# A change to a kernel

A Trainium2 kernel in raw Bass. Each change is traced through the code before it is run; then its result is given, and at the end why.

## The inputs

From the reference program:

~~~python
D_MODEL = 1024
BATCH = 1
SEQ = 512
DEPTH = 2
N_MIXERS = 2
D_FF = 2816
EPS = 1e-6
A_HEADS = 4
A_DK = 128
A_DV = 256
A_QK = A_HEADS * A_DK
A_V = A_HEADS * A_DV
A_CONV = 4
A_CHUNK = 64
A_PROJ = 2 * A_QK + 2 * A_V + 2 * A_HEADS
B_HEADS = 4
B_DH = 128
B_DV = 2 * B_DH
B_QK = B_HEADS * 2 * B_DH
B_V = B_HEADS * B_DV
B_PROJ = 2 * B_QK + B_V
ROPE_THETA = 500000.0
ROPE_DIM = B_DH // 4
Q_BLOCK = 128
N_A = (DEPTH + 1) // 2
N_B = DEPTH // 2
kernel_name = "hybrid_mlstm_diffattn_macaron_adaln"
_drawn_inputs = setup_inputs
def setup_inputs(seed: int = 0) -> dict:
    key = jax.random.key(seed)
    ks = jax.random.split(key, 24)
    f32 = jnp.float32
    def nrm(k, shape, scale):
        return jax.random.normal(k, shape, f32) * scale
    x = nrm(ks[0], (BATCH, SEQ, D_MODEL), 1.0)
    c = nrm(ks[1], (BATCH, D_MODEL), 1.0)
    offs = jax.random.randint(ks[2], (BATCH, 1), 0, 1024, dtype=jnp.int32)
    positions = (offs + jnp.arange(SEQ, dtype=jnp.int32)[None, :]).astype(jnp.int32)
    ada_w = nrm(ks[3], (DEPTH, D_MODEL, 9 * D_MODEL), 0.3 * D_MODEL ** -0.5)
    ada_base = jnp.zeros((DEPTH, 3, 3, D_MODEL), f32).at[:, :, 2, :].set(1.0)
    ada_b = (ada_base + nrm(ks[4], (DEPTH, 3, 3, D_MODEL), 0.02)).reshape(DEPTH, 9 * D_MODEL)
    norm_g = 1.0 + nrm(ks[5], (DEPTH, 3, D_MODEL), 0.02)
    ffn_w13 = nrm(ks[6], (DEPTH, 2, D_MODEL, 2 * D_FF), D_MODEL ** -0.5)
    ffn_w2 = nrm(ks[7], (DEPTH, 2, D_FF, D_MODEL), D_FF ** -0.5)
    a_w_in = nrm(ks[8], (N_A, D_MODEL, A_PROJ), D_MODEL ** -0.5)
    a_conv_w = nrm(ks[9], (N_A, A_CONV, 2 * A_QK), A_CONV ** -0.5)
    a_conv_b = nrm(ks[10], (N_A, 2 * A_QK), 0.02)
    i_bias = nrm(ks[11], (N_A, A_HEADS), 0.1)
    f_bias = jnp.linspace(3.0, 6.0, A_HEADS, dtype=f32)[None, :] + nrm(ks[12], (N_A, A_HEADS), 0.1)
    a_b_if = jnp.concatenate([i_bias, f_bias], axis=-1)
    a_norm_g = 1.0 + nrm(ks[13], (N_A, A_V), 0.02)
    a_w_out = nrm(ks[14], (N_A, A_V, D_MODEL), A_V ** -0.5)
    b_w_in = nrm(ks[15], (N_B, D_MODEL, B_PROJ), D_MODEL ** -0.5)
    b_lam = nrm(ks[16], (N_B, 4, B_DH), 0.1)
    b_norm_g = 1.0 + nrm(ks[17], (N_B, B_DV), 0.02)
    b_w_out = nrm(ks[18], (N_B, B_V, D_MODEL), B_V ** -0.5)
    final_g = 1.0 + nrm(ks[19], (D_MODEL,), 0.02)
    return {"x": x, "c": c, "positions": positions, "ada_w": ada_w, "ada_b": ada_b,
            "norm_g": norm_g, "ffn_w13": ffn_w13, "ffn_w2": ffn_w2,
            "a_w_in": a_w_in, "a_conv_w": a_conv_w, "a_conv_b": a_conv_b, "a_b_if": a_b_if,
            "a_norm_g": a_norm_g, "a_w_out": a_w_out,
            "b_w_in": b_w_in, "b_lam": b_lam, "b_norm_g": b_norm_g, "b_w_out": b_w_out,
            "final_g": final_g}
def setup_inputs(seed=0):
    import zlib
    import numpy as np
    out = dict(_drawn_inputs(seed))
    spreads = {}
    factors = {'a_conv_b': 8.0, 'a_norm_g': 12.773, 'b_norm_g': 23.937, 'final_g': 7.907}
    for name, (base, spread) in spreads.items():
        noise = np.random.default_rng([zlib.crc32(name.encode()), seed]).standard_normal(out[name].shape)
        drawn = base * np.exp(spread * noise) if base else spread * noise
        out[name] = __import__('jax').numpy.asarray(drawn.astype(out[name].dtype))
    for name, factor in factors.items():
        out[name] = (out[name] * factor).astype(out[name].dtype)
    return out
~~~

## The kernel

This version passes the check below. Parts that the changes do not touch are left out, as marked.

~~~python
import math
from contextlib import ExitStack
import numpy as np
import concourse.bass as bass
from concourse import mybir
F32 = mybir.dt.float32
F32R = mybir.dt.float32r
I32 = mybir.dt.int32
ALU = mybir.AluOpType
ACT = mybir.ActivationFunctionType
AX = mybir.AxisListType
P = 128
D = 1024
S = 512
FF = 2816
KT = D // P
FT = FF // P
ST = S // P
HEADS = 4
# ... lines 20 to 23 left out
LAYERS = 2
SUBS = 3 * LAYERS
# ... lines 26 to 72 left out
O_B_OUT = more_uses(O_B, 2 * HEADS, 2 * HEADS)
O_F3 = more_uses(O_B_OUT, 1, 1)
O_FFN = (O_F0, O_F1, O_F2, O_F3)
N_FFN = (0, 2, 3, 5)
SQUARES = (KT + 1, KT + 4, KT + 1, KT + 1, KT + 4, KT + 1)
SQ_BASE = tuple(sum(SQUARES[:r]) for r in range(SUBS))
ADD_BASE = tuple(SQ_BASE[r] + r for r in range(SUBS))
Q_F0 = 0
Q_A = Q_F0 + KT
# ... lines 82 to 84 left out
Q_B = Q_F2 + 2 * KT
Q_B_OUT = Q_B + 2 * KT
Q_F3 = Q_B_OUT + KT
Q_RESULT = Q_F3 + 2 * KT
Q_IN = (Q_F0, Q_A, Q_F1, Q_F2, Q_B, Q_F3, Q_RESULT)
HALVES = tuple(SQ_BASE[r] - KT * r for r in range(SUBS))
QK_TILE = tuple(8 * (r % 4 // 2) + 2 * (r // 4) + r % 2 for r in range(16))
H2 = S // 2
# ... lines 93 to 99 stand in the diff
COLS = {}
_n = 0
for _name, _w in (("ada_b", SLICES * KT), ("norm_g", SUBS * KT), ("final_g", KT),
# ... lines 103 to 115 left out
def build_trunk(nc, x_rows, c_row, cols, gate_bias, rope_rows, positions, ada, w13, w2, wa, wb, out):
    ctx = ExitStack()
    with ctx:
        def sem(name):
            return ctx.enter_context(nc.semaphore(name))
# ... lines 121 to 129 left out
        h_hi = place("h_hi", [P, KT, S], F32R)
        h_lo = place("h_lo", [P, KT, S], F32R)
# ... lines 132 to 134 left out
        mod = at("mod", [P, KT, S], F32, arena_home + 8192)
        w_hi = [place(f"w_hi{i}", [P, 1024], F32R) for i in range(SLOTS)]
        w_lo = [place(f"w_lo{i}", [P, 1024], F32R) for i in range(SLOTS)]
        buf = [place(f"buf{i}", [P, S]) for i in range(2)]
# ... lines 139 to 146 left out
        region = top[0]
        g_hi = place("g_hi", [P, FT, S], F32R)
        g_lo = place("g_lo", [P, FT, S], F32R)
        region_end = top[0]
        col = place("col", [P, N_COLS])
        ada_v = place("ada_v", [P, SLICES, KT])
# ... lines 153 to 158 left out
        scale_col = place("scale_col", [P, KT])
        gate_col = place("gate_col", [P, KT])
        ones = place("ones", [P, P])
# ... lines 162 to 183 left out
        def carve(parts, start, end):
            made = []
            for name, shape in parts:
                made.append(at(name, shape, F32, start))
                start += int(np.prod(shape[1:])) * 4
            assert start <= end, (parts, start - end)
            return made
        early_ada, x_tok, raw2, raw3 = carve(
            [("early_ada", [P, KT, EARLY, 1024]), ("x_tok", [P, ST, D]), ("raw2", [P, 1024]), ("raw3", [P, 1024])],
            region, region_end)
        early_raw = (raw2, raw3)
        ada_early = carve([("ada_early0", [P, 1024]), ("ada_early1", [P, 1024])], region + 65536, region_end)
        T1, T3, T2, T4 = range(4)
        t_home = ((x_home + 8192, x_home + 12288), (sq_home, sq_home + 4096), (x_home, x_home + 4096),
                  (ada_region, ada_region + 4096))
# ... lines 199 to 207 stand in the diff
        a_wt = carve([("a_wt0", [P, 1280]), ("a_wt1", [P, 1280])], ada_region, region)
        y_home = (ada_region, region + 16384)
        y_hi = [at(f"y_hi{i}", [P, S], F32R, y_home[i]) for i in range(2)]
        y_lo = [at(f"y_lo{i}", [P, S], F32R, y_home[i] + 2048) for i in range(2)]
        b_qk, b_v, b_o, b_at0, b_at1, b_rot, b_tmp = carve(
            [("b_qk", [P, 16, S]), ("b_v", [P, ST, 1024]), ("b_o", [P, 8, S]),
             ("b_at0", [P, ST, S]), ("b_at1", [P, ST, S]),
             ("b_rot", [ROPE_DIM, S]), ("b_tmp", [ROPE_DIM, S])], region, region_end)
        b_at = (b_at0, b_at1)
        b_p0, b_p1 = carve([("b_p0", [P, 2, S]), ("b_p1", [P, 2, S])], ada_region, region)
        b_p = (b_p0, b_p1)
        b_cos, b_sin, trig_a, trig_b = carve(
# ... lines 220 to 224 left out
        stats = ctx.enter_context(nc.psum_tensor("stats", [P, 2, S], F32))
        stat, aux = stats[:, 0, :], stats[:, 1, :]
# ... lines 227 to 242 left out
        src_ready = sem("src_ready")
        act_hi_ready = sem("act_hi_ready")
        act_lo_ready = sem("act_lo_ready")
        g_hi_ready = sem("g_hi_ready")
        g_lo_ready = sem("g_lo_ready")
        full_ready = sem("full_ready")
# ... lines 249 to 297 left out
        neg_m_loaded = sem("neg_m_loaded")
        exp_m_loaded = sem("exp_m_loaded")
        diag_ready = sem("diag_ready")
# ... lines 301 to 306 stand in the diff
        a_sq_ready = sem("a_sq_ready")
        a_pair_ready = sem("a_pair_ready")
        a_ss_done = sem("a_ss_done")
# ... lines 310 to 331 left out
        stored = sem("stored")
# ... lines 333 to 335 left out
        def read_out(eng, T, n):
            eng.wait_ge(acc_free[n % 4], T[n % 4] + n // 4 + 1)
        OPENING, EVEN = (0, 0, 2, 5, 8), (0, 2, 4, 6, 8)
        def tiles_of(tiles, n, cuts):
            return tiles[cuts[n]:cuts[n + 1]]
        def right_sum(t):
# ... lines 342 to 348 stand in the diff
        def ada_place(sl, k):
            if sl in PLAIN_SLICES:
                return (sl - EARLY) * KT + k
# ... lines 352 to 357 left out
        def tok(half):
            return slice(half * H2, (half + 1) * H2)
        def head_bank(h, d):
            return outp[:, d, :] if h == HEADS - 1 else (stat, aux)[d][:, :]
        def mean_bank(half):
            return aux[:, 0:H2] if half == 0 else stat[:, H2:S]
# ... lines 364 to 379 left out
        def _(sp):
            def load_unit(u, src, n=1024, after=None):
                base, more = u
                if 2 <= base < 4:
                    sp.dma_start(early_raw[base - 2][:, :], src).then_inc(early_raw_loaded[base - 2], 16)
                    return
                if base in (4, 5):
                    sp.wait_ge(lo_ready, base - 4 + 1)
                elif after is not None:
                    sp.wait_ge(lo_ready, after)
                elif base > 5:
                    sp.wait_ge(lo_ready, base + more - RAWS + 1)
                sp.dma_start(raw[base % RAWS][:, 0:n], src).then_inc(raw_loaded[base % RAWS], 16)
            def load_ada(sl, k):
                a = ada_place(sl, k)
                if a >= 4:
                    sp.wait_ge(ada_used, a - 3)
                elif a >= 2:
                    sp.wait_ge(x_turned, KT)
                    sp.wait_ge(x_tok_summed, ST)
# ... lines 400 to 406 left out
            def ffn_fast(p):
                B, W, n = U_FAST[p], W_FFN[p], N_FFN[p]
                def store_x(half):
                    sp.wait_ge(src_ready, Q_IN[n] + KT * (half + 1 if p else 1))
                    sp.dma_start(x_copy[:, :, tok(half)], x[:, :, tok(half)]).then_inc(x_stored, 16)
                def load_pair(j):
                    for part, buffer in enumerate(fast_raw(j)):
                        if j == 0:
                            sp.wait_ge(lo_ready, B - (B - 1 - buffer) % RAWS)
                        elif j == 1:
                            sp.wait_ge(t_lo_ready, 4 * (p + 1))
                        else:
                            sp.wait_ge(lo_ready, B + FAST_SLOTS * (j - 2) + 3)
                        sp.dma_start(raw[buffer], w13[p * N13 + 2 * (PLAIN[p] + j) + part])\
                          .then_inc(raw_loaded[buffer], 16)
                if p == 0:
# ... lines 423 to 429 stand in the diff
                            store_x(1)
                    for m in range(2 * PLAIN[p] - 4, 2 * PLAIN[p]):
                        load13(p, m)
# ... lines 433 to 445 left out
                sp.wait_ge(unit_done, W)
                sp.dma_start(x[:, :, :], x_copy).then_inc(x_loaded, 16)
                if p == 2:
                    sp.wait_ge(product_made, FAST_BEFORE[p] + FAST[p])
                    sp.dma_start(pos_i[:, :], positions.broadcast_to([ROPE_DIM, S])).then_inc(pos_loaded, 16)
# ... lines 451 to 460 left out
            sp.dma_start(col[:, :], cols).then_inc(col_loaded, 16)
# ... lines 462 to 464 left out
            for k in range(KT):
                if k < 4:
                    load13(0, k)
                sp.dma_start(early_ada[:, k, :, :], ada[k:k + KT + 1:KT].rearrange("u p n -> p u n"))\
                  .then_inc(early_loaded[k], 16)
            ffn_fast(0)
            def spread_row(n, row, dst, ready, loaded):
                sp.wait_ge(ready, 1)
                sp.dma_start(row_copy[n], rows[:, row, :]).then_inc(row_stored, 16)
                sp.wait_ge(row_stored, 16 * (n + 1))
                sp.dma_start(dst[:, :, :], row_copy[n].unsqueeze(0).broadcast_to([P, HEADS, S])).then_inc(loaded, 16)
            for u in range(UNITS_A):
                load_unit((U_A + u, 0), wa[u])
                if u == 14:
                    spread_row(0, 4, neg_m, m_rows_ready, neg_m_loaded)
                if u == 18:
                    spread_row(1, 6, exp_m, em_row_ready, exp_m_loaded)
            sp.wait_ge(av_done, HEADS)
            sp.dma_start(cond[:, :], c_row.broadcast_to([P, D])).then_inc(c_loaded, 16)
            ffn_fast(1)
            ffn_fast(2)
            with sp.Fori(0, UNITS_B // 4) as i:
                for k in range(4):
# ... lines 488 to 498 stand in the diff
            pool.memset(mask_st[:, :], 0.0).then_inc(pool_step, 1)
            pool.memset(mask_ts[:, :], 0.0).then_inc(pool_step, 1)
            pool.memset(ones[:, :], 1.0).then_inc(pool_consts, 1)
# ... lines 502 to 522 left out
        def _(pe):
# ... lines 524 to 538 left out
            def first_group(U, T, n):
# ... lines 540 to 545 left out
                for half in range(2):
                    together = 3 if half else 2
                    for k in range(KT):
                        pe.wait_ge(act_lo_ready, Q_IN[n] + 8 * half + k + 1)
# ... lines 550 to 562 left out
            def out_product(U, T, q, s, k, early=()):
                pe.wait_ge(act_lo_ready, q + k + 1)
# ... lines 565 to 599 left out
            def opening_group():
                def product(s, k):
# ... lines 602 to 604 left out
                    pe.wait_ge(act_lo_ready, k + 1)
# ... lines 606 to 625 left out
            def seven_products(p, j, more=0):
                B, F, T = U_FAST[p] + FAST_SLOTS * j, FAST_BEFORE[p], T_FFN[p]
# ... lines 628 to 668 left out
            def ffn(p):
                U, T, W = U_FFN[p], T_FFN[p], W_FFN[p]
# ... lines 671 to 728 left out
            def mixer_a():
                U, T = U_A, T_A
# ... lines 731 to 734 left out
                unit(U + 8, 0, aux[:, :])
                v_half(U + 9, T, 8)
                pe.wait_ge(m_rows_ready, 1)
                for j in range(ST):
                    last = pe.transpose(stat[:, 4 * j:4 * j + 4], rows[:, 2, j * P:(j + 1) * P],
                                        ident[0:HEADS, 0:HEADS])
                last.then_inc(u_turned, 1)
                v_half(U + 13, T, 12)
                def o_tile(t):
# ... lines 744 to 747 left out
                    unit(U + 17 + t, 0, stat[:, :])
                def scores(h):
                    for j in range(ST):
                        take_acc(T, 16 + 4 * h + j)
# ... lines 752 to 767 stand in the diff
                                             start=j == 0, stop=j == ST - 1)
                    last.then_inc(av_done, 1)
                def head_sum(h, bank):
                    pe.wait_ge(a_pair_ready, h + 1)
                    for j in range(ST):
                        last = pe.matmul(bank[:, ST * h + j:ST * h + j + 1],
                                         a_qk[:, h, j * P:(j + 1) * P], ones[:, 0:1], start=True, stop=True)
                    last.then_inc(a_ss_done, 1)
                def spread_inverse(h, bank):
                    pe.wait_ge(a_inv_ready, h + 1)
                    pe.matmul(bank, ones[:, :], neg_m[:, h, :], start=True, stop=True)\
# ... lines 779 to 802 left out
                pe.wait_ge(den_read, 4)
# ... lines 804 to 823 left out
            def mixer_b():
                U, T = U_B, T_B
# ... lines 826 to 916 left out
            pe.matmul(aux[:, 0:2], ones[:, :], lam_mul[:, :], start=True, stop=True).then_inc(lam_sum_done, 1)
# ... lines 918 to 931 left out
            pe.matmul(aux[:, :], ones[:, :], rstd[:, :], start=True, stop=True).then_inc(rstd_spread, 2)
# ... lines 933 to 939 left out
        def _(act):
# ... lines 941 to 950 left out
            def split_high(q, k, t=slice(0, S), bias=None, dst=None):
                act.wait_ge(src_ready, q + 1)
                if bias is None:
                    ins = act.activation(h_hi[:, k, t] if dst is None else dst, buf[k % 2][:, t], ACT.Copy)
                else:
                    ins = act.activation(h_hi[:, k, t], modulated_home(q, k)[:, t], ACT.Identity,
                                         bias=bias[:, k:k + 1])
                ins.then_inc(act_hi_ready, 1)
# ... lines 959 to 962 left out
            def norm(n, U, last_square, mixer=False):
# ... lines 964 to 977 left out
                for k in range(KT):
                    split_high(Q_IN[n] + KT + k, k, tok(1), ada_v[:, 3 * n, :])
# ... lines 980 to 982 left out
            def gate_of(p, f):
# ... lines 984 to 987 left out
                act.activation(buf[j][:, :], acc[:, 2 * j, :], ACT.Silu).then_inc(acc_free[2 * j], 1)
            def product_high(p, f):
                j = f % 2
                act.wait_ge(acc_free[2 * j + 1], T_FFN[p][2 * j + 1] + f // 2 + 1)
                act.activation(g_hi[:, f, :], buf[j][:, :], ACT.Copy).then_inc(g_hi_ready, 1)
            def fast_pairs(p):
# ... lines 994 to 1000 stand in the diff
                    t = (T1, T3, T2, T4)[i]
                    act.wait_ge(t_summed, 4 * p + i + 1)
                    if t in (T1, T2):
# ... lines 1004 to 1023 left out
                def fast_gate(j):
                    act.wait_ge(unit_done, B + FAST_SLOTS * (j + 1))
                    act.wait_ge(g_lo_ready, FT * p + PLAIN[p] + j - 1)
                    act.activation(buf[j % 2][:, :].rearrange("p (a s) -> p a s", a=2), gate_halves(j), ACT.Silu)\
                       .then_inc(gate_made, 1)
                def fast_high(j):
                    act.wait_ge(product_made, F + j + 1)
                    act.activation(g_hi[:, PLAIN[p] + j, :], buf[j % 2][:, :], ACT.Copy).then_inc(g_hi_ready, 1)
                U = U_FFN[p] + 2 * c
                high_part(U + 4)
# ... lines 1034 to 1046 stand in the diff
                gate_of(p, c + 2)
                for n in range(2):
                    factor_high(0, n)
# ... lines 1050 to 1115 left out
            def mixer_a():
                U, T = U_A, T_A
                for t in range(8):
                    high_part(U + t + 4)
                    read_out(act, T, t)
                    act.activation(a_qk[:, t, :], buf[t % 2][:, :], ACT.Silu).then_inc(a_qk_ready, 1)
# ... lines 1122 to 1127 left out
                act.activation(rows[:, 6, :], rows[:, 5, :], ACT.Ln, bias=1.0).then_inc(f_log_ready, 1)
                def o_gate(t):
                    act.wait_ge(unit_done, U + 17 + t + 1)
                    act.activation(a_o[:, t, :], stat[:, :], ACT.Tanh, scale=0.5).then_inc(a_o_ready, 1)
                def decays(h):
                    act.wait_ge(diag_ready, h + 1)
                    if h >= 2:
                        act.wait_ge(av_done, h - 1)
                    for j in range(ST):
                        u = u_col[:, 4 * j + h:4 * j + h + 1]
                        o = WT_OFF[j]
                        ins = act.activation(a_wt[h % 2][:, o:o + P], buf[h % 2][:, j * P:(j + 1) * P],
                                             ACT.Exp, bias=u)
                        if j < ST - 1:
                            ins = act.activation(a_wt[h % 2][:, o + P:o + S - j * P],
                                                 neg_m[:, h, (j + 1) * P:S], ACT.Exp, bias=u)
                    ins.then_inc(decay_ready, 1)
# ... lines 1145 to 1154 left out
                def keep_factor(h, bank):
                    act.wait_ge(a_inv_spread, h + 1)
                    act.activation(exp_m[:, h, :], bank, ACT.Copy).then_inc(a_factor_ready, 1)
# ... lines 1158 to 1186 left out
                act.wait_ge(av_done, 4)
# ... lines 1188 to 1209 left out
            def mixer_b():
                U, T = U_B, T_B
# ... lines 1212 to 1234 left out
                def exps(n):
# ... lines 1236 to 1240 left out
                    for c in range(2):
                        act.activation(b_p[n % 2][:, c, 0:(i + 1) * P], acc[:, 2 + c, 0:(i + 1) * P], ACT.Exp,
                                       bias=neg_max[:, n % 2, c:c + 1], accum_out=row_sum[:, n % 2, c:c + 1])\
# ... lines 1244 to 1261 left out
                def keep_factor(h):
                    act.wait_ge(b_inv_spread, h + 1)
                    act.activation(b_qk[:, 9 + 2 * h, :], aux[:, :], ACT.Copy).then_inc(b_factor_ready, 1)
# ... lines 1265 to 1318 left out
            def scale_column(k):
                act.wait_ge(scale_summed, k + 1)
                act.activation(scale_col[:, k:k + 1], early_sum[:, 1, k:k + 1], ACT.Identity,
                               scale=col[:, COLS["norm_g"] + k:COLS["norm_g"] + k + 1],
                               bias=gate_col[:, k:k + 1]).then_inc(scale_made, 1)
            def shift_column(k):
                if k in POOL_SHIFTS:
                    n = POOL_SHIFTS.index(k) + 1
# ... lines 1327 to 1330 left out
                else:
                    act.wait_ge(shift_summed, k + 1 - sum(n < k for n in POOL_SHIFTS))
                act.activation(ada_v[:, 0, k:k + 1], early_sum[:, 0, k:k + 1], ACT.Identity,
                               bias=col[:, COLS["ada_b"] + k:COLS["ada_b"] + k + 1]).then_inc(shift_made, 1)
# ... lines 1335 to 1344 stand in the diff
            act.wait_ge(col_loaded, 16)
            act.wait_ge(early_bias, 1)
            scale_column(0)
# ... lines 1348 to 1368 left out
        def _(dve):
            chain = [0]
            def link(ins):
                chain[0] += 1
                ins.then_inc(dve_step, 1)
                dve.wait_ge(dve_step, chain[0])
# ... lines 1375 to 1381 left out
            def lows(q, bias, make, t=slice(0, S)):
                def low(k):
                    dve.wait_ge(act_hi_ready, q + k + 1)
                    hi = h_hi[:, k, t].bitcast(F32)
                    if bias is None:
                        ins = dve.tensor_tensor(h_lo[:, k, t], buf[k % 2][:, t], hi, ALU.subtract)
                    else:
                        ins = dve.scalar_tensor_tensor(out=h_lo[:, k, t], in0=modulated_home(q, k)[:, t],
                                                       scalar=bias[:, k:k + 1], in1=hi,
                                                       op0=ALU.add, op1=ALU.subtract)
# ... lines 1392 to 1399 stand in the diff
            def inverse_rms(n, half):
                dve.wait_ge(std_ready, 2 * n + half + 1)
                dve.reciprocal(rstd[:, tok(half)], rstd[:, tok(half)]).then_inc(rstd_ready, 1)
            def norm(n, U, update=None, add=None, mixer=False):
                dve.wait_ge(ada_ready, 3 * n + 2 - EARLY)
                dve.scalar_tensor_tensor(out=scale_col[:, :], in0=ada_v[:, 3 * n + 1, :], scalar=1.0,
                                         in1=colv("norm_g", n * KT, KT), op0=ALU.add, op1=ALU.mult)\
                   .then_inc(scale_ready, 1)
                def between(k):
# ... lines 1409 to 1412 left out
                    if k == 4:
                        add(4)
                        update(5)
                    if k == 5:
                        add(5)
# ... lines 1418 to 1423 left out
                def modulated(k, half):
# ... lines 1425 to 1430 left out
                    dve.scalar_tensor_tensor(out=modulated_home(Q_IN[n], k)[:, tok(half)], in0=x[:, k, tok(half)],
                                             scalar=scale_col[:, k:k + 1], in1=rstd[:, tok(half)],
                                             op0=ALU.mult, op1=ALU.mult).then_inc(src_ready, 1)
# ... lines 1434 to 1463 left out
            def add_square(r, i, t, more=0):
                dve.wait_ge(sq_done, SQ_BASE[r] + i + 1 + more)
                dve.wait_ge(sq_added, ADD_BASE[r] + i + 1 + more)
                dve.tensor_tensor(sumsq[:, t], sumsq[:, t], sq[:, t], ALU.add).then_inc(sq_added, 1)
            def ada_tile(src, by, total, done):
                dve.tensor_tensor_reduce(out=src, in0=src, in1=by, scale=1.0, scalar=0.0,
                                         op0=ALU.mult, op1=ALU.add, accum_out=total).then_inc(done, 1)
# ... lines 1471 to 1504 left out
            def fast_pairs(p):
                B, W, F, c = U_FAST[p], W_FFN[p], FAST_BEFORE[p], PLAIN[p] - 4
                U = U_FFN[p] + 2 * c
                def right_sum_of(i):
# ... lines 1509 to 1511 left out
                    dve.wait_ge(full_ready, KT * p + (KT if i else KT // 2))
# ... lines 1513 to 1515 left out
                def right_low(i):
# ... lines 1517 to 1519 left out
                    if t == T2:
                        ins = dve.scalar_tensor_tensor(out=t_lo[t][:, :, :], in0=right_sum(t), scalar=-1.0, in1=hi,
                                                       op0=ALU.mult, op1=ALU.subtract)
                    else:
                        ins = dve.tensor_tensor(t_lo[t][:, :, :], right_sum(t), hi, ALU.subtract)
                    ins.then_inc(t_lo_ready, 1)
# ... lines 1526 to 1690 left out
            def mixer_a():
                U, T = U_A, T_A
                for t in range(8):
# ... lines 1694 to 1699 left out
                    for back in range(1, TAPS):
                        ins = dve.scalar_tensor_tensor(out=y[:, back:S], in0=p[:, 0:S - back],
# ... lines 1702 to 1705 left out
                    ins.then_inc(acc_free[t % 4], 1)
# ... lines 1707 to 1711 left out
                dve.tensor_scalar(R[0], aux[0:HEADS, :], gbias[:, 0:1], None, ALU.add).then_inc(dve_step, 1)
# ... lines 1713 to 1726 left out
                link(dve.tensor_tensor_scan(R[3], R[2], R[2], 0.0, ALU.max, ALU.max))
                link(dve.tensor_scalar(R[4], R[3], -1.0, None, ALU.mult))
                dve.tensor_tensor(R[5], R[1], R[3], ALU.add).then_inc(m_rows_ready, 1)
                v_evac(U + 9, a_v, 0, 0)
                dve.wait_ge(u_turned, 1)
                dve.tensor_copy(u_col[:, :], stat[:, 0:ST * HEADS]).then_inc(u_col_ready, 1)
                def diagonal(h):
# ... lines 1734 to 1736 left out
                    dve.tensor_tensor(buf[h % 2][:, :].rearrange("p (j k) -> p j k", k=P),
                                      neg_m[:, h, :].rearrange("p (j k) -> p j k", k=P),
                                      mask_st[:, :].unsqueeze(1).broadcast_to([P, ST, P]), ALU.add)\
                       .then_inc(diag_ready, 1)
                def weights(h):
                    dve.wait_ge(decay_ready, h + 1)
                    for j in range(ST):
                        dve.wait_ge(st_done, 4 * h + j + 1)
                        w = a_wt[h % 2][:, WT_OFF[j]:WT_OFF[j] + S - j * P]
# ... lines 1746 to 1753 stand in the diff
                    chain[0] += 1
                    dve.wait_ge(dve_step, chain[0])
# ... lines 1756 to 1761 stand in the diff
                def gated(t):
                    dve.wait_ge(a_o_ready, t + 1)
                    dve.scalar_tensor_tensor(out=a_o[:, t, :], in0=a_o[:, t, :], scalar=1.0,
                                             in1=a_h[:, t, :], op0=ALU.add, op1=ALU.mult)\
                       .then_inc(gated_ready, 1)
                def pair(h):
                    dve.wait_ge(a_sq_ready, h + 1)
                    dve.tensor_tensor(a_qk[:, h, :], a_qk[:, h, :], a_qk[:, 4 + h, :], ALU.add)\
                       .then_inc(a_pair_ready, 1)
                def inverse(h):
                    cs = slice(ST * h, ST * h + ST)
                    dve.wait_ge(a_std_ready, h + 1)
                    link(dve.reciprocal(head_inv[:, cs], head_std[:, cs]))
                    dve.tensor_tensor(neg_m[:, h, :].rearrange("p (j k) -> p j k", k=P),
# ... lines 1776 to 1778 left out
                link(dve.tensor_scalar(ag_col[:, :], colv("a_norm_g", 0, 8), 0.5, None, ALU.mult))
                diagonal(0)
                diagonal(1)
                v_evac(U + 13, a_v, 1, 3)
                weights(0)
# ... lines 1784 to 1794 stand in the diff
                low_part(U + 25)
                gated(0)
# ... lines 1797 to 1804 stand in the diff
                gated(3)
                pair(2)
                low_part(U + 27)
                def make(t):
                    h = t // 2
                    if t >= 2:
                        dve.wait_ge(act_lo_ready, Q_A_OUT + t - 1)
                    dve.wait_ge(a_factor_ready, h + 1)
                    dve.wait_ge(gated_ready, t + 1)
                    dve.scalar_tensor_tensor(out=buf[t % 2][:, :], in0=a_o[:, t, :],
                                             scalar=ag_col[:, t:t + 1], in1=exp_m[:, h, :],
                                             op0=ALU.mult, op1=ALU.mult).then_inc(src_ready, 1)
                def low(t):
                    lo, hi = (y_lo[t][:, :], y_hi[t][:, :]) if t < 2 else (h_lo[:, t, :], h_hi[:, t, :])
# ... lines 1819 to 1830 stand in the diff
                make(3)
                inverse(2)
                low(2)
                pair(3)
                low(3)
# ... lines 1836 to 1839 left out
                low(4)
                inverse(3)
                low(5)
                make(6)
                make(7)
                low(6)
                low(7)
# ... lines 1847 to 1859 left out
            def trig_arguments():
# ... lines 1861 to 1865 left out
                dve.tensor_scalar(C, B, math.pi / 2, None, ALU.add).then_inc(trig_arg, 1)
            def mixer_b():
                U, T = U_B, T_B
# ... lines 1869 to 1876 left out
                def rope(t):
# ... lines 1878 to 1883 left out
                    dve.tensor_tensor(q, b_tmp[:, :], b_rot[:, :], ALU.add).then_inc(rope_done, 1)
# ... lines 1885 to 1893 left out
                def combine(n):
# ... lines 1895 to 1902 left out
                    dve.scalar_tensor_tensor(out=pr[:, 0, 0:N], in0=pr[:, 0, 0:N], scalar=inv[:, 0:1],
                                             in1=pr[:, 1, 0:N], op0=ALU.mult, op1=ALU.add).then_inc(p_ready, 1)
# ... lines 1905 to 1922 left out
                def make(t):
                    h = t // 2
                    if t >= 2:
                        dve.wait_ge(act_lo_ready, Q_B_OUT + t - 1)
                    dve.wait_ge(b_factor_ready, h + 1)
                    dve.scalar_tensor_tensor(out=buf[t % 2][:, :], in0=b_o[:, t, :],
                                             scalar=bg_col[:, t % 2:t % 2 + 1], in1=b_qk[:, 9 + 2 * h, :],
                                             op0=ALU.mult, op1=ALU.mult).then_inc(src_ready, 1)
                def low(t):
                    dve.wait_ge(act_hi_ready, Q_B_OUT + t + 1)
                    dve.tensor_tensor(h_lo[:, t, :], buf[t % 2][:, :], h_hi[:, t, :].bitcast(F32), ALU.subtract)\
                       .then_inc(act_lo_ready, 1)
# ... lines 1935 to 1990 left out
            dve.scalar_tensor_tensor(out=gate_col[:, :], in0=colv("ada_b", KT, KT), scalar=1.0,
                                     in1=colv("norm_g", 0, KT), op0=ALU.add, op1=ALU.mult).then_inc(early_bias, 1)
            dve.wait_ge(lam_sum_done, 1)
            dve.tensor_copy(lam_exp[:, :], aux[:, 0:2]).then_inc(lam_sum_kept, 1)
# ... lines 1995 to 1999 left out
            link(dve.reciprocal(inv_col[:, :], std_col[:, :]))
# ... lines 2001 to 2006 left out
            def first_tiles(k):
                dve.wait_ge(early_loaded[k], 16)
                ada_tile(early_ada[:, k, 1, :], cond_bank, early_sum[:, 1, k:k + 1], scale_summed)
                if k not in POOL_SHIFTS:
                    ada_tile(early_ada[:, k, 0, :], cond_bank, early_sum[:, 0, k:k + 1], shift_summed)
            def first_modulated(k):
                dve.wait_ge(scale_made, k + 1)
                if k == 0:
# ... lines 2015 to 2027 stand in the diff
            for k in range(KT):
                first_modulated(k)
                if k + 1 < KT:
# ... lines 2031 to 2039 left out
            update, add = ffn(3)
            for half in range(2):
                if half:
                    update()
                    add()
                inverse_rms(SUBS, half)
                dve.wait_ge(rstd_ready, 2 * SUBS + half + 1)
                for k in range(KT):
                    dve.scalar_tensor_tensor(out=x[:, k, tok(half)], in0=x[:, k, tok(half)],
                                             scalar=colv("final_g", k), in1=rstd[:, tok(half)],
                                             op0=ALU.mult, op1=ALU.mult).then_inc(src_ready, 1)
# ... lines 2051 to 2097 left out
~~~

## The check

Each version is built for the chip and then run in the instruction-level simulator with its race detector on. The run must end, and the outputs must be finite and agree with the reference within bounds. A version can fail by a data race, a semaphore race, a deadlock, NaN or inf, wrong values, a read of memory that it has not written, or a refusal by the build. The simulator fills memory that was never written with NaN and refuses most reads of bytes that still belong to an earlier tile.

## Change 1, to the kernel above

~~~diff
--- before.py
+++ after.py
@@ -93,7 +93,7 @@
 LATE_MIXER = (2, 3, 5, 6)
 SLICES = 9 * LAYERS
 EARLY = 2
-POOL_SHIFTS = (4, 5, 6)
+POOL_SHIFTS = (4, 5, 6, 7)
 PLAIN_SLICES = (2, 3)
 LATE_SLICES = ((4, 9), (9, 14), (14, 18))
 MOST = 5
@@ -199,9 +199,11 @@
         t_hi = [at(f"t_hi{i}", [P, KT // 2, H2], F32R, t_home[i][0]) for i in range(4)]
         t_lo = [at(f"t_lo{i}", [P, KT // 2, H2], F32R, t_home[i][1]) for i in range(4)]
         x_copy = nc.dram_tensor("x_copy", (P, KT, S), F32, kind="Internal").ap()
-        a_qk, a_v, a_o, a_h, neg_m, exp_m = carve(
+        a_qk, a_v, a_o, a_h, neg_m, exp_m, a_ws0, a_ws1 = carve(
             [("a_qk", [P, 8, S]), ("a_v", [P, ST, 1024]), ("a_o", [P, 8, S]), ("a_h", [P, 8, S]),
-             ("neg_m", [P, HEADS, S]), ("exp_m", [P, HEADS, S])], region, region_end)
+             ("neg_m", [P, HEADS, S]), ("exp_m", [P, HEADS, S]), ("a_ws0", [P, S - P]), ("a_ws1", [P, S - P])],
+            region, region_end)
+        a_ws = (a_ws0, a_ws1)
         rows = at("rows", [HEADS, 8, S], F32, region + 3 * 16384)
         row_copy = nc.dram_tensor("row_copy", (2, HEADS, S), F32, kind="Internal").ap()
         WT_OFF = (0, 512, 896, 1152)
@@ -301,6 +303,8 @@
         decay_ready = sem("decay_ready")
         st_done = sem("st_done")
         av_done = sem("av_done")
+        weights_summed = sem("weights_summed")
+        den_done = sem("den_done")
         den_read = sem("den_read")
         a_o_ready = sem("a_o_ready")
         gated_ready = sem("gated_ready")
@@ -342,7 +346,9 @@
             rows, half = ((0, 0), (0, 1), (1, 1), (1, 0))[t]
             return mod[:, rows * KT // 2:(rows + 1) * KT // 2, tok(half)]
         def modulated_home(q, k):
-            return mod[:, k, :] if any(Q_IN[n] <= q < Q_IN[n] + 2 * KT for n in N_FFN[1:]) else buf[k % 2]
+            return mod[:, k % homes(q), :]
+        def homes(q):
+            return KT if any(Q_IN[n] <= q < Q_IN[n] + 2 * KT for n in N_FFN[1:]) else 4
         def late_tiles(p, o, m):
             tiles = [(sl, k) for k in range(KT) for sl in range(*LATE_SLICES[p])][6 * o:6 * o + 6]
             return tiles[2 * m:2 * m + 2]
@@ -423,7 +429,7 @@
                     for i, sl in enumerate(PLAIN_SLICES):
                         for m in range(4):
                             load13(p, 4 * i + 4 + m)
-                            for k in (range(0, 0), range(0, 2), range(2, 5), range(5, 8))[m] if i == 0 else (2 * m, 2 * m + 1):
+                            for k in (range(0, 0), range(0, 4), range(4, 6), range(6, 8))[m] if i == 0 else (2 * m, 2 * m + 1):
                                 load_ada(sl, k)
                         if i == 0:
                             store_x(0)
@@ -488,11 +494,11 @@
                     load_unit((U_B + k, 4 * i), wb[4 * i + k])
             ffn_fast(3)
             for half in range(2):
-                for k in (0, 4):
-                    sp.wait_ge(src_ready, Q_IN[SUBS] + 8 * half + k + 4)
-                    sp.dma_start(out[k:k + 4, :, tok(half)].rearrange("k p s -> p k s"),
-                                 x[:, k:k + 4, tok(half)]).then_inc(stored, 16)
-            sp.wait_ge(stored, 16 * 4)
+                for k, n in ((0, 4), (4, 2), (6, 2)):
+                    sp.wait_ge(src_ready, Q_IN[SUBS] + 8 * half + k + n)
+                    sp.dma_start(out[k:k + n, :, tok(half)].rearrange("k p s -> p k s"),
+                                 x[:, k:k + n, tok(half)]).then_inc(stored, 16)
+            sp.wait_ge(stored, 16 * 6)
         @block.gpsimd
         def _(pool):
             pool.memset(ident[:, :], 0.0).then_inc(pool_step, 1)
@@ -752,16 +758,19 @@
                         pe.matmul(acc[:, j, 0:S - j * P], a_qk[:, 4 + h, j * P:(j + 1) * P],
                                   a_qk[:, h, j * P:S], start=True, stop=True).then_inc(st_done, 1)
                 def mix(h, between=()):
+                    if h:
+                        pe.wait_ge(den_read, h)
+                    pe.wait_ge(weights_summed, h + 1)
+                    pe.matmul(aux[:, 0:P], ones[:, :], a_wt[h % 2][:, 0:P], start=True, stop=True)
+                    pe.matmul(aux[:, P:S], ones[:, :], a_ws[h % 2][:, :], start=True, stop=True)\
+                      .then_inc(den_done, 1)
                     pe.wait_ge(out_free[0], O_A[0] + h + 1)
                     pe.wait_ge(out_free[1], O_A[1] + h + 1)
-                    if h:
-                        pe.wait_ge(den_read, h)
                     for j in range(ST):
                         if j in between:
                             between[j]()
                         read_out(pe, T, 16 + 4 * h + j)
                         w = a_wt[h % 2][:, WT_OFF[j]:WT_OFF[j] + S - j * P]
-                        pe.matmul(aux[:, j * P:S], ones[:, :], w, start=j == 0, stop=j == ST - 1)
                         for d in range(2):
                             c0 = h * DV + d * P
                             last = pe.matmul(outp[:, d, j * P:S], a_v[:, j, c0:c0 + P], w,
@@ -994,7 +1003,7 @@
                 B, W, F, c = U_FAST[p], W_FFN[p], FAST_BEFORE[p], PLAIN[p] - 4
                 def full_modulated(ks):
                     for k in ks:
-                        act.wait_ge(act_lo_ready, Q_IN[N_FFN[p]] + KT + k + 1)
+                        act.wait_ge(act_lo_ready, Q_IN[N_FFN[p]] + (KT if p else 0) + k + 1)
                         act.activation(mod[:, k, :], mod[:, k, :], ACT.Identity,
                                        bias=ada_v[:, 3 * N_FFN[p], k:k + 1]).then_inc(full_ready, 1)
                 def right_high(i):
@@ -1034,13 +1043,11 @@
                 gate_of(p, c)
                 high_part(U + 5)
                 product_high(p, c)
-                if p:
-                    full_modulated(range(KT // 2))
+                full_modulated(range(KT // 2))
                 gate_of(p, c + 1)
                 high_part(U + 6)
                 product_high(p, c + 1)
-                if p:
-                    full_modulated(range(KT // 2, KT))
+                full_modulated(range(KT // 2, KT))
                 high_part(U + 7)
                 for i in range(4):
                     right_high(i)
@@ -1335,10 +1342,8 @@
             def first_split(k):
                 act.wait_ge(src_ready, k + 1)
                 act.wait_ge(shift_made, k + 1)
-                act.activation(h_hi[:, k, :], stat[:, :], ACT.Identity, bias=ada_v[:, 0, k:k + 1])\
+                act.activation(h_hi[:, k, :], mod[:, k, :], ACT.Identity, bias=ada_v[:, 0, k:k + 1])\
                    .then_inc(act_hi_ready, 1)
-                act.activation(mod[:, k, :], stat[:, :], ACT.Identity, bias=ada_v[:, 0, k:k + 1])\
-                   .then_inc(full_ready, 1)
             high_part(0)
             keep_x(4)
             keep_x(5)
@@ -1392,8 +1397,8 @@
                     ins.then_inc(act_lo_ready, 1)
                 for k in range(KT + 1):
                     if k < KT:
-                        if k >= 2:
-                            dve.wait_ge(act_lo_ready, q + k - 1)
+                        if k >= homes(q):
+                            dve.wait_ge(act_lo_ready, q + k - homes(q) + 1)
                         make(k)
                     if k >= 1:
                         low(k - 1)
@@ -1746,8 +1751,19 @@
                         dve.scalar_tensor_tensor(out=w, in0=acc[:, j, 0:S - j * P], scalar=DK ** -0.5, in1=w,
                                                  op0=ALU.mult, op1=ALU.mult)\
                            .then_inc(acc_free[j], 1)
-                def heads_out(h):
-                    dve.wait_ge(av_done, h + 1)
+                    for j in range(1, ST):
+                        if j == 1:
+                            read_out(dve, T, 16 + 4 * h)
+                        read_out(dve, T, 16 + 4 * h + j)
+                        n = (j - 1) * P
+                        w = a_wt[h % 2][:, P:S] if j == 1 else a_ws[h % 2][:, n:]
+                        ins = dve.tensor_tensor(a_ws[h % 2][:, n:], w,
+                                                a_wt[h % 2][:, WT_OFF[j]:WT_OFF[j] + S - j * P], ALU.add)
+                        if j < ST - 1:
+                            link(ins)
+                    ins.then_inc(weights_summed, 1)
+                def divisor(h):
+                    dve.wait_ge(den_done, h + 1)
                     dve.wait_ge(exp_m_loaded, 16)
                     dve.scalar_tensor_tensor(out=rstd[:, :], in0=aux[:, :], scalar=-1.0, in1=exp_m[:, h, :],
                                              op0=ALU.mult, op1=ALU.max).then_inc(dve_step, 1)
@@ -1756,6 +1772,8 @@
                     dve.tensor_tensor(rstd[:, :], aux[:, :], rstd[:, :], ALU.max).then_inc(den_read, 1)
                     dve.wait_ge(den_read, h + 1)
                     link(dve.reciprocal(sq[:, :], rstd[:, :]))
+                def heads_out(h):
+                    dve.wait_ge(av_done, h + 1)
                     for d in range(2):
                         dve.tensor_tensor(a_h[:, 2 * h + d, :], outp[:, d, :], sq[:, :], ALU.mult)\
                            .then_inc(out_free[d], 1)
@@ -1784,11 +1802,13 @@
                 low_part(U + 21)
                 weights(1)
                 diagonal(2)
+                divisor(0)
+                heads_out(0)
                 low_part(U + 22)
                 diagonal(3)
-                heads_out(0)
                 weights(2)
                 low_part(U + 23)
+                divisor(1)
                 heads_out(1)
                 low_part(U + 24)
                 weights(3)
@@ -1797,8 +1817,9 @@
                 gated(1)
                 pair(0)
                 pair(1)
+                divisor(2)
+                heads_out(2)
                 low_part(U + 26)
-                heads_out(2)
                 inverse(0)
                 inverse(1)
                 gated(2)
@@ -1819,12 +1840,13 @@
                     dve.wait_ge(act_hi_ready, Q_A_OUT + t + 1)
                     dve.tensor_tensor(lo, buf[t % 2][:, :], hi.bitcast(F32), ALU.subtract)\
                        .then_inc(act_lo_ready, 1)
+                divisor(3)
                 make(0)
+                heads_out(3)
                 make(1)
+                low(0)
                 gated(4)
-                low(0)
                 gated(5)
-                heads_out(3)
                 low(1)
                 low_part(U + 28)
                 make(2)
@@ -2015,13 +2037,11 @@
                     dve.wait_ge(rstd_spread, 2)
                 if k >= 4:
                     dve.wait_ge(x_kept_act, k - 3)
-                if k:
-                    dve.wait_ge(act_lo_ready, k)
-                dve.scalar_tensor_tensor(out=stat[:, :], in0=x[:, k, :], scalar=scale_col[:, k:k + 1],
+                dve.scalar_tensor_tensor(out=mod[:, k, :], in0=x[:, k, :], scalar=scale_col[:, k:k + 1],
                                          in1=aux[:, :], op0=ALU.mult, op1=ALU.mult).then_inc(src_ready, 1)
             def first_low(k):
-                dve.wait_ge(full_ready, k + 1)
-                dve.scalar_tensor_tensor(out=h_lo[:, k, :], in0=stat[:, :], scalar=ada_v[:, 0, k:k + 1],
+                dve.wait_ge(act_hi_ready, k + 1)
+                dve.scalar_tensor_tensor(out=h_lo[:, k, :], in0=mod[:, k, :], scalar=ada_v[:, 0, k:k + 1],
                                          in1=h_hi[:, k, :].bitcast(F32), op0=ALU.add, op1=ALU.subtract)\
                    .then_inc(act_lo_ready, 1)
             first_tiles(0)
~~~

### Trace

1. Hunks in order.
- `POOL_SHIFTS` gains 7: `shift_column`, `first_tiles`, and a Pool loop that is not printed.
- `carve` adds `a_ws0`, `a_ws1`, [128, 384] fp32.
- New semaphores `weights_summed`, `den_done`.
- `modulated_home`/`homes`: the mixer norms move from `buf` to `mod[:, k % 4]`.
- `load_ada` order for slice 2: groups 0, 4, 2, 2.
- Result stores: 6 instead of 4, final wait 96.
- `mix`: the divisor becomes two matmuls into `aux`, ahead of the value products.
- `full_modulated` also runs for p = 0; `first_split` reads `mod` and loses its second activation.
- `lows`: the reuse wait depends on `homes(q)`.
- `weights` sums into `a_ws`; `heads_out` splits off `divisor`; both are moved among the DVE calls.
- `first_modulated` writes `mod` instead of `stat`; `first_low` waits on `act_hi_ready`.

2. `POOL_SHIFTS`. For k = 7, `first_tiles` skips the shift tile and `shift_column` takes the Pool branch with n = 4. For k = 0..3 the other branch waits `k + 1`, as before. The scale tile for 7 stays on DVE. The Pool body and lines 1327 to 1330 are left out, so nothing printed shows a mismatch.

3. `carve` space. The region is 2 × 22 × 2048 = 90112 bytes. Four arrays of 16384 plus two of 8192 make 81920; two of 1536 bring 84992, leaving 5120. `rows` ends at 65536. The new bytes overlay `g_lo` tiles 18 and 19 and the early `raw2`. FFN 0 has finished with both before mixer A, and `divisor(3)` waits for the last PE read of `a_ws` before DVE proceeds to the next FFN's `g_lo`. Space closes.

4. Is `a_ws` the right sum? For j = 1, n = 0 it is `a_wt[P:S]` (block 0, tokens 128..511) plus `a_wt[512:896]`, both 384 wide. For j = 2, n = 128 it adds `a_wt[896:1152]`, 256 wide. For j = 3, n = 256 it adds `a_wt[1152:1280]`, 128 wide. Tokens 0..127 have only block 0, which the first matmul takes from `a_wt[:, 0:P]`. The total equals the four former accumulating products.

5. Same-engine hazards there. The Trainium skill's Vector engine page says that a read after write on DVE needs a semaphore. `read_out(dve, T, 16 + 4 * h + j)` waits for `acc_free[j] >= T[j] + 5 + h`, the increment of the weight write just issued. Sums j = 1 and 2 go through `link`; the last increments `weights_summed`. `link` raises `chain` and `dve_step` together, so later links still match.

6. PSUM. The two matmuls share one bank, both `start=True`. The PSUM page says that the start clears bits and not data over the bank; the first group is already complete, so the second start costs nothing. 384 fp32 columns fit a bank, and the operands are fp32 in SBUF. Head 0 has no `den_read` wait, but `weights_summed >= 1` comes after DVE's reading of the gate rows from `aux`. For h = 1..3, `den_read >= h` stands in front of the overwrite.

7. Reuse across heads. `a_ws[0]` for h = 2 is rewritten by `weights(2)`, which follows `divisor(0)` and its `den_done >= 1`. For h = 3, `divisor(1)` precedes `weights(3)`. `a_wt[0]` is rewritten by `decays(2)` after `av_done >= 1`; that increment follows PE's wait on `weights_summed`, so DVE's sum reads are covered too.

8. `sq` is a suspicion: `divisor(h+1)` writes it after `den_done`, which PE now raises before its `out_free` waits. Is `heads_out(h)`'s read still ordered? Between `heads_out(0)` and `divisor(1)` stands `weights(2)` with links; between 1 and 2, `weights(3)`; between 2 and 3, `inverse(0)` with a link. `divisor` itself also waits on `dve_step` before its reciprocal. The read precedes the write.

9. Deadlock through moved calls. `divisor(0)` needs the start of mix(0), whose weights are ready. `heads_out(0)` now precedes `low_part(U + 22)` and `diagonal(3)`. If PE needed `o_tile(5)`, unit U+22, before `av_done` reaches 1, this would stop; the PE call order is left out. `decays(2)` itself waits `av_done >= 1`, so mix(0) depends on neither `weights(2)` nor `diagonal(3)`. `heads_out(2)` before `low_part(U + 26)`: the o tiles end at U+24, and later units feed the output product, which needs `make`, called later. `divisor(3)` needs `den_done` 4, now at the front of mix(3), and `make(0)` follows it. `heads_out(3)` before `low(0)` depends on the same unseen order; no printed line makes a cycle.

10. First norm. `first_modulated(k)` writes a separate `mod[:, k, :]`, so the dropped `act_lo_ready` wait protected only the single `stat`. `first_split` waits `src_ready >= k + 1`; `first_low` waits `act_hi_ready >= k + 1`, which also follows `shift_made`. Then `full_modulated` adds the bias in place after `act_lo_ready >= k + 1`, so both readers of the raw value have finished. Q_F0 has only KT entries, hence the offset 0 for p = 0.

11. `full_ready` count. FFN 0 formerly got 8 from `first_split` and now 8 from `full_modulated`: 4, then 8. `right_sum_of` waits for 4 or 8 at p = 0 and 12 or 16 at p = 1. It matches.

12. Mixer norms with four homes. `make(4)` writes `mod[:, 0]` after `act_lo_ready >= q + 1`, that is `low(0)`, which itself follows ACT's split; `make(7)` waits `q + 4`. The halves use disjoint columns. FFN norms have eight homes, so no wait is needed within a half. Could `lows` with bias None be hit with `buf`? The printed mixer outputs use their own `low`, and no printed call passes None.

13. What else lives under `mod`? `load_pair(1)` waits for all `t_lo_ready`, which suggests that fast raw tiles may overlay it. FFN 1 is followed directly by an FFN norm writing all eight tiles, so the mixers' four tiles fit the same pattern. The homes of the rope tables are left out, so step 13 cannot exclude them.

14. Loads and stores. Tiles 2 and 3 need only the x turning; tiles 4 and 5 at m = 2 need `ada_used` 1 and 2, where formerly 2 was needed after the next weight load. The DVE order for these tiles is left out. The stores wait for +4, +6, +8 per half and total 96.

15. Weighing. No printed line gives a race, a wrong sum or a space fault. The riskiest new access is PE's read of `a_ws` ahead of the value products, closed by `pe.wait_ge(weights_summed, h + 1)`. The remaining doubt is a cycle through unseen PE order at `heads_out(0)` or at the earlier `load_ada`, then an unseen tenant of `mod`. The forecast is a pass.

Verdict before the run: it passes the check (chance of passing: 75 in 100).

### Result

The version passed the check. It also gave the right result on a Trainium2 chip.

## Why change 1 passed

A near version failed with a data race:

~~~text
PsumBankConflict: PSUM bank conflict (core 0): DVE READ(stats) and the earlier Activation READ(stats) both use PSUM bank 6, partitions 0-31, and nothing orders them: the earlier instruction is Activation instruction #20 and engine DVE is only synchronized with Activation instructions through #19.
Prior Instruction I-8656 : ACT Activation out=[dt.float32@mod_53_set:[[4096, 128], [1, 512]]] in=[dt.float32@stats_set:[[1024, 128], [1, 512]], dt.float32@ada_v_74_set:[[144, 128], [1, 1]], 1, 0] func=ActivationFunctionType.Identity  update:S[full_ready]++1
[cut]
~~~

From that version to this one:

~~~diff
--- before.py
+++ after.py
@@ -1004,5 +1004,5 @@
                 def full_modulated(ks):
                     for k in ks:
-                        act.wait_ge(act_lo_ready, Q_IN[N_FFN[p]] + KT + k + 1)
+                        act.wait_ge(act_lo_ready, Q_IN[N_FFN[p]] + (KT if p else 0) + k + 1)
                         act.activation(mod[:, k, :], mod[:, k, :], ACT.Identity,
                                        bias=ada_v[:, 3 * N_FFN[p], k:k + 1]).then_inc(full_ready, 1)
@@ -1044,11 +1044,9 @@
                 high_part(U + 5)
                 product_high(p, c)
-                if p:
-                    full_modulated(range(KT // 2))
+                full_modulated(range(KT // 2))
                 gate_of(p, c + 1)
                 high_part(U + 6)
                 product_high(p, c + 1)
-                if p:
-                    full_modulated(range(KT // 2, KT))
+                full_modulated(range(KT // 2, KT))
                 high_part(U + 7)
                 for i in range(4):
@@ -1345,8 +1343,6 @@
                 act.wait_ge(src_ready, k + 1)
                 act.wait_ge(shift_made, k + 1)
-                act.activation(h_hi[:, k, :], stat[:, :], ACT.Identity, bias=ada_v[:, 0, k:k + 1])\
+                act.activation(h_hi[:, k, :], mod[:, k, :], ACT.Identity, bias=ada_v[:, 0, k:k + 1])\
                    .then_inc(act_hi_ready, 1)
-                act.activation(mod[:, k, :], stat[:, :], ACT.Identity, bias=ada_v[:, 0, k:k + 1])\
-                   .then_inc(full_ready, 1)
             high_part(0)
             keep_x(4)
@@ -2042,12 +2038,9 @@
                 if k >= 4:
                     dve.wait_ge(x_kept_act, k - 3)
-                if k:
-                    dve.wait_ge(act_lo_ready, k)
-                    dve.wait_ge(full_ready, k)
-                dve.scalar_tensor_tensor(out=stat[:, :], in0=x[:, k, :], scalar=scale_col[:, k:k + 1],
+                dve.scalar_tensor_tensor(out=mod[:, k, :], in0=x[:, k, :], scalar=scale_col[:, k:k + 1],
                                          in1=aux[:, :], op0=ALU.mult, op1=ALU.mult).then_inc(src_ready, 1)
             def first_low(k):
                 dve.wait_ge(act_hi_ready, k + 1)
-                dve.scalar_tensor_tensor(out=h_lo[:, k, :], in0=stat[:, :], scalar=ada_v[:, 0, k:k + 1],
+                dve.scalar_tensor_tensor(out=h_lo[:, k, :], in0=mod[:, k, :], scalar=ada_v[:, 0, k:k + 1],
                                          in1=h_hi[:, k, :].bitcast(F32), op0=ALU.add, op1=ALU.subtract)\
                    .then_inc(act_lo_ready, 1)
~~~

The easiest place to break was the first norm. The near version's message names ACT's `mod` activation, which reads `stats` and increments `full_ready`, and a DVE read of `stats`. That DVE read is likely `first_low`'s `in0=stat[:, :]`.

There, `first_low` waited only on `act_hi_ready`, which the preceding activation raises. ACT's second read of `stat` was therefore unordered: DVE was synchronized through #19, the reader is #20. The kernel before the change was protected by `dve.wait_ge(full_ready, k + 1)` in `first_low`.

The deciding rule comes from the message, and the Trainium skill's PSUM page agrees: two engines on one bank and quadrant collide, reads against reads included.

This version keeps the early wait but puts the intermediate in SBUF, `out=mod[:, k, :]`, with one tile per k. ACT then has a single `first_split` read and nothing in the pair touches `stat`. The dropped `act_lo_ready` wait guarded reuse of the single `stat`, which eight tiles do not need.

The bias is added in place later by `full_modulated`. With `(KT if p else 0)` it waits for `first_low`'s `act_lo_ready` at k + 1, so the raw value is no longer needed. Its 8 increments of `full_ready` replace the 8 removed from `first_split`.

The trace in hindsight. The forecast was right. Step 10 decided it, with step 11's count of 4, then 8. It showed the separate `mod` tiles and the `act_lo_ready` wait before the in-place bias. It did not name the read-against-read bank conflict that the removed second activation would have caused, and step 15 ranked `a_ws` as riskier.

Step 14 is false in "need only the x turning": tiles 2 and 3 wait for `x_turned` at `KT` and also `x_tok_summed` at `ST`.

Steps 2, 9, 13 and 14 left doubts on unprinted lines: the Pool body, PE and DVE order, and other tenants of `mod`. The pass settles these as no failure under the check; the printed code alone did not.

To carry over. When a wait moves to an earlier semaphore of the same engine, list that engine's later accesses to the same PSUM bank and quadrant: a second read there still needs ordering, unless the shared intermediate moves elsewhere, as here out of PSUM.
